# A change to a kernel

A Trainium2 kernel in raw Bass. Each change is traced through the code before it is run; then its result is given, and at the end why.

## The inputs

From the reference program:

~~~python
D_MODEL = 1024
BATCH = 1
SEQ = 1024
DEPTH = 1
DEC_BATCH = 8
DEC_SEQ = 8
PAST_LEN = 8192
PAGE_SIZE = 128
GDN_HEADS = 4
GDN_DK = 128
GDN_DV = 128
CONV_W = 4
GDN_CHUNK = 64
MLA_HEADS = 4
Q_LORA = 256
KV_LORA = 256
QK_NOPE = 128
QK_ROPE = 64
V_DIM = 128
ROPE_THETA = 10000.0
QBLK = 128
N_EXPERTS = 64
TOP_K = 8
N_GROUPS = 8
TOPK_GROUPS = 4
D_EXPERT = 256
D_SHARED = 256
ROUTED_SCALE = 2.5
EXPERT_BLOCK = 128
PLE_DIM = 256
EPS = 1e-6
GDN_QK_W = GDN_HEADS * GDN_DK
GDN_V_W = GDN_HEADS * GDN_DV
CONV_CH = 2 * GDN_QK_W + GDN_V_W
MLA_V_W = MLA_HEADS * V_DIM
MIX_WIDTH = GDN_V_W + MLA_V_W
MLA_Q_W = MLA_HEADS * (QK_NOPE + QK_ROPE)
MLA_SCALE = (QK_NOPE + QK_ROPE) ** -0.5
IN_SIZES = (CONV_CH, GDN_V_W, GDN_HEADS, GDN_HEADS, Q_LORA, KV_LORA, QK_ROPE)
IN_SPLITS = [int(s) for s in np.cumsum(IN_SIZES)[:-1]]
IN_WIDTH = int(sum(IN_SIZES))
kernel_name = 'hybrid_gdn_mla_moe_ple_step'
~~~

The reference program's inputs, by name, type and shape:

~~~text
x_prompt: float32 [1, 1024, 1024]
x_sample: float32 [8, 8, 1024]
p_prompt: float32 [1, 1, 1024, 256]
p_sample: float32 [1, 8, 8, 256]
cache_ckv: float32 [1, 640, 128, 256]
cache_krope: float32 [1, 640, 128, 64]
state_gdn: float32 [1, 8, 4, 128, 128]
state_conv: float32 [1, 8, 3, 1536]
page_table: int32 [8, 64]
g_mix: float32 [1, 1024]
w_in: float32 [1, 1024, 2632]
gdn_conv_w: float32 [1, 4, 1536]
gdn_a_log: float32 [1, 4]
gdn_dt_bias: float32 [1, 4]
gdn_norm: float32 [1, 128]
mla_g_q: float32 [1, 256]
mla_w_uq: float32 [1, 256, 768]
mla_g_kv: float32 [1, 256]
mla_w_uk: float32 [1, 256, 4, 128]
mla_w_uv: float32 [1, 256, 4, 128]
w_out: float32 [1, 1024, 1024]
g_ffn: float32 [1, 1024]
w_router: float32 [1, 1024, 64]
router_bias: float32 [1, 64]
w_exp_gate: float32 [1, 64, 1024, 256]
w_exp_up: float32 [1, 64, 1024, 256]
w_exp_down: float32 [1, 64, 256, 1024]
w_sh_gate: float32 [1, 1024, 256]
w_sh_up: float32 [1, 1024, 256]
w_sh_down: float32 [1, 256, 1024]
g_ple: float32 [1, 1024]
w_ple_gate: float32 [1, 1024, 1024]
w_ple_proj: float32 [1, 256, 1024]
g_final: float32 [1024]
~~~

## The kernel

This version passes the check below. Parts that the changes do not touch are left out, as marked.

~~~python
from collections import namedtuple
from contextlib import ExitStack
import numpy as np
import concourse.bass as bass
from concourse import mybir
F32 = mybir.dt.float32
I32 = mybir.dt.int32
ALU = mybir.AluOpType
ACT = mybir.ActivationFunctionType
AX_X = mybir.AxisListType.X
P = 128
D = 1024
KD = D // P
TP = 8
NT = TP + 1
SB, ST = 8, 8
SR = SB * ST
H = 4
DK = 128
CC = 3 * H
R = 256
RO = 64
ZW, LW, TW = H * DK, 2 * R, RO + 2 * H
NW = ZW + LW + TW
# ... lines 25 to 44 left out
Turn = namedtuple("Turn", "e g j u r tail more tails moved last is_static")
# ... lines 46 to 128 left out
def phase_gdn(nc, d):
# ... lines 130 to 138 left out
    with ExitStack() as st, Semaphores(nc) as s:
# ... lines 140 to 143 left out
        wn = early[:, 0:KD * NW].rearrange("p (k n) -> p k n", k=KD)
        wq = area[:, 0:KD * CC * P].rearrange("p (k n) -> p k n", k=KD)
        front = area[:, KD * CC * P:]
        g_bc, xb, un = (front[:, D * n:D * n + D] for n in range(3))
# ... lines 148 to 162 left out
        zb = c.sb("p2_z", [P, 2, ZW + 2 * H])
# ... lines 164 to 194 left out
        S = c.sb("p2_S", W4)
# ... lines 196 to 213 left out
        wn_in = [s.sem(f"p1_wn_in{n}") for n in range(2)]
# ... lines 215 to 262 left out
        dve_T = s.sem("p2_dve_T")
        dve_TT = s.sem("p2_dve_TT")
        dve_vn = s.sem("p2_dve_vn")
        dve_S = s.sem("p2_dve_S")
        dve_o_normed = s.sem("p2_dve_o_normed")
        act_softplus = s.sem("p2_act_softplus")
        act_roots = s.sem("p2_act_roots")
        act_egrow = s.sem("p2_act_egrow")
        act_decay = s.sem("p2_act_decay")
        act_kbT = s.sem("p2_act_kbT")
        act_W = s.sem("p2_act_W")
        act_nwT = s.sem("p2_act_nwT")
        act_vn = s.sem("p2_act_vn")
        act_o = s.sem("p2_act_o")
        act_o_root = s.sem("p2_act_o_root")
        act_oT = s.sem("p2_act_oT")
        pool_kb = s.sem("p2_pool_kb")
        pool_kd = s.sem("p2_pool_kd")
        pool_gate = s.sem("p2_pool_gate")
        pool_C = s.sem("p2_pool_C")
        pool_zeroed = s.sem("p2_pool_zeroed")
        s_turned_in = s.sem("p2_s_turned_in")
        s_turned_out = s.sem("p2_s_turned_out")
        s_state_pe = s.sem("p2_s_state_pe")
        s_state_dve = s.sem("p2_s_state_dve")
        s_state_kd = s.sem("p2_s_state_kd")
        STEPS = range(-2, TP + 2)
        def count(t):
            return 3 if t == TP else LV
        def done(t, l):
            return LV * t + l + 1
        def below_done(t, l):
            return (LV - 1) * t + l + 1
        def copied(t, l):
            return (LV - 1) * t + l
        def T(h):
            return X[:, 0, h]
        def TT(h):
            return X[:, 1, h]
        def even(ap, l):
            return ap.rearrange("p (b two n) -> p b two n", two=2, n=1 << l)[:, :, 0]
        def odd(ap, l):
            return ap.rearrange("p (b two n) -> p b two n", two=2, n=1 << l)[:, :, 1]
        def all_heads(ap, l, two):
            return ap.rearrange("p h (b two n) -> p (h b) two n", two=2, n=1 << l)[:, :, two]
        def tile(n):
            return n if 0 <= n <= TP else None
        with nc.Block() as block:
            @block.sync
            def _(sp):
                def load(p):
                    if p:
                        sp.wait_ge(u_ready, p)
                    sp.dma_start(xb[:], d["x"][p]).then_inc(x_in, 16)
                def store_latents(p):
                    sp.wait_ge(nat_out, 3 * p + 3)
                    sp.dma_start(d["nat"][p, :, ZW:ZW + LR], lat[:]).then_inc(nat_stored, 16)
                def store(t):
                    sp.wait_ge(act_oT, t + 1)
                    sp.dma_start(d["oT"][t, :, 0:H], oT[:]).then_inc(out_stored, 16)
                def load_ahead():
                    sp.wait_ge(nat_done, 3 * NT)
                    sp.wait_ge(u_ready, NT)
                    sp.wait_ge(nat_stored, 16 * NT)
                    at = early_parts(early)
                    sp.dma_start(pages[:], d["pages"]).then_inc(pages_in, 16)
                    for i, t in enumerate((TP, 0)):
                        sp.dma_start(at["lt"][:, i], d["nat"][t, :, ZW:ZW + LW + RO]).then_inc(ahead_in, 16)
                        sp.dma_start(at["cs"][:, i, 0], d["cos"][t]).then_inc(ahead_in, 16)
                        sp.dma_start(at["cs"][:, i, 1], d["sin"][t]).then_inc(ahead_in, 16)
                    for dst, src in ((at["gq"], d["g_q"].partition_broadcast(P)), (at["gkv"], d["g_kv"].partition_broadcast(P)),
                                     (at["w_uk"], d["w_uk"]), (at["w_uq"], d["w_uq"])):
                        sp.dma_start(dst, src).then_inc(ahead_in, 16)
                    sp.wait_ge(pages_in, 16)
                    kt, vt = cache_parts(area, 0)
                    ids = nc.values_load_multi_w_load_instructions(pages[0:1, 0:JJ * PCC], [mybir.EngineType.SP],
                                                                   min_val=0, max_val=d["cache"].shape[0] - 1)[1]
                    for n, page in enumerate(ids):
                        sp.dma_start(kt[:, n // PCC, n % PCC], d["cacheT"][page]).then_inc(chunk_in, 16)
                        sp.dma_start(vt[:, n // PCC, n % PCC], d["cache"][page]).then_inc(chunk_in, 16)
# ... lines 343 to 353 stand in the diff
                                 (dt_bc, d["dt_bias"].partition_broadcast(P)),
                                 (ea_bc, d["a_log"].partition_broadcast(P))):
                    sp.dma_start(dst[:], src).then_inc(consts_in, 16)
                sp.dma_start(sc[:], d["state_conv"]).then_inc(conv_state_in, 16)
                for k in STEPS:
                    p = tile(k + 2)
                    if p is not None:
                        store_latents(p)
                        if p + 2 <= TP:
                            load(p + 2)
                        if p == TP - 1:
                            sp.wait_ge(qkv_out, 3 * TP)
                            sp.dma_start(d["conv_p"], qx[:, :, P:P + 3]).then_inc(tails_stored, 16)
                        if p == TP:
                            sp.wait_ge(tails_ready, 1)
                            sp.dma_start(d["conv_s"], sc[:]).then_inc(tails_stored, 16)
                            sp.wait_ge(qkv_done, 3 * NT)
                            sp.dma_start(Ss, d["state"]).then_inc(state_in, 16)
                    if k >= 1:
                        store(k - 1)
                    if p == TP:
                        load_ahead()
                    if k == TP - 1:
                        sp.wait_ge(dve_S, TP)
                        sp.dma_start(d["gdn_p"], S[:]).then_inc(state_stored, 16)
                sp.wait_ge(s_state_dve, SB)
                sp.dma_start(d["gdn_s"], Ss).then_inc(state_stored, 16)
                sp.wait_ge(nat_stored, 16 * NT)
                sp.wait_ge(ahead_in, 16 * 10)
                sp.wait_ge(chunk_in, 16 * 2 * JJ * PCC)
                sp.wait_ge(tails_stored, 32)
                sp.wait_ge(out_stored, 16 * NT)
                sp.wait_ge(state_stored, 32)
            @block.tensor
            def _(pe):
                def heads(dst, lhs, rhs, **k):
                    for h in range(H):
                        i = pe.matmul(dst(h), lhs(h), rhs(h), **({"start": True, "stop": True} | k))
                    return i
                def turn_u(p, a):
                    pe.wait_ge(u_ready, p + 1)
                    if p:
                        pe.wait_ge(nat_out, 3 * p - 1 + a)
                    for n in range(4):
                        k = 4 * a + n
                        i = pe.transpose((psA, psB)[a][:, n * P:(n + 1) * P], un[:, k * P:(k + 1) * P], ident[:])
                    i.then_inc(u_turned, 1)
                def nat(p, n, first, last):
                    at, w = ((0, ZW), (ZW + LW, TW), (ZW, LW))[n]
                    bank = (psB, psA, psB)[n]
                    if first == 0:
                        pe.wait_ge(wn_in[min(n, 1)], 16)
                        if n == 0:
                            pe.wait_ge(qkv_out, 3 * p + 2)
                        if n == 1:
                            pe.wait_ge(qkv_out, 3 * p + 3)
                        if n == 2:
                            pe.wait_ge(nat_out, 3 * p + 1)
                    for k in range(first, last):
                        i = pe.matmul(bank[:, 0:w], uT[:, k], wn[:, k, at:at + w], start=(k == 0), stop=(k == KD - 1),
                                      skip_group_check=True)
                    if last == KD:
                        i.then_inc(nat_done, 1)
                def qkv(p, m):
                    n = m // 4
                    bank = (psA, psB, psA)[n]
                    if m == 0:
                        pe.wait_ge(uT_ready, 2 * p + 2)
                    if m == 8:
                        pe.wait_ge(qkv_out, 3 * p + 1)
                    if m % 4 == 0:
                        pe.wait_ge(wq_in[n], 16)
                    for k in range(KD):
                        i = pe.matmul(bank[:, m % 4 * P:(m % 4 + 1) * P], wq[:, k, m * P:(m + 1) * P], uT[:, k],
                                      start=(k == 0), stop=(k == KD - 1))
                    if m % 4 == 3:
                        i.then_inc(qkv_done, 1)
                def raw(t):
                    pe.wait_ge(y_ready, t + 1)
                    if t:
# ... lines 434 to 512 left out
                def tail(t):
# ... lines 514 to 543 left out
                for k in STEPS:
# ... lines 545 to 571 left out
                    if k >= 1:
                        tail(k - 1)
# ... lines 574 to 595 left out
            def _(act):
                def norm(p):
# ... lines 598 to 600 left out
                    act.activation(un[:], xb[:], ACT.Square, accum_out=ss[:])
# ... lines 602 to 609 left out
                def z_out(p):
# ... lines 611 to 613 left out
                    act.copy(zb[:, p % 2, 0:ZW], psB[:, 0:ZW]).then_inc(nat_out, 1)
                def rest_out(p):
# ... lines 616 to 618 left out
                    act.copy(zb[:, p % 2, ZW:ZW + 2 * H], psA[:, RO:RO + 2 * H]).then_inc(nat_out, 1)
# ... lines 620 to 625 left out
                def silu_z(p):
                    act.drain()
                    act.activation(zb[:, p % 2, 0:ZW], zb[:, p % 2, 0:ZW], ACT.Silu).then_inc(z_ready, 1)
                def gates(t):
                    act.wait_ge(dve_gates, t + 1)
                    act.activation(t0[:], zb[:, t % 2, ZW:ZW + H], ACT.Exp, scale=-1.0)
# ... lines 632 to 736 left out
            def _(dve):
                def norm(p):
# ... lines 739 to 741 left out
                    dve.scalar_tensor_tensor(un[:], xb[:], ss[:], g_bc[:], ALU.mult, ALU.mult).then_inc(u_ready, 1)
# ... lines 743 to 781 left out
                def gates_in(t):
                    dve.wait_ge(nat_out, 3 * t + 2)
                    dve.tensor_tensor(g[:], zb[:, t % 2, ZW + H:ZW + 2 * H], dt_bc[:], ALU.add)
# ... lines 785 to 873 left out
                def sample_core(t):
# ... lines 875 to 880 left out
                    for b in range(SB):
                        last = ST * (b + 1) - 1
                        dve.wait_ge(s_state_pe, b + 1)
                        for h in range(H):
                            i = dve.scalar_tensor_tensor(Ss[:, b, h], Ss[:, b, h], egrow[:, h, last:last + 1],
# ... lines 886 to 946 left out
            def _(pool):
# ... lines 948 to 972 left out
                def gated(t):
# ... lines 974 to 976 left out
                    pool.tensor_tensor(gate[:, t % 2], zb[:, t % 2, 0:ZW].rearrange("p (h n) -> p h n", h=H),
# ... lines 978 to 1010 left out
def phase_attention(nc, d):
# ... lines 1012 to 1044 left out
    with d["lent"], ExitStack() as st, Semaphores(nc) as s:
# ... lines 1046 to 1113 left out
        before = c.sb("at_before", [P, P])
# ... lines 1115 to 1281 left out
        with nc.Block() as block:
            @block.sync
            def _(sp):
                tile = lambda i: TP if i == 0 else i - 1
                def load_tile(i):
# ... lines 1287 to 1292 left out
                    sp.dma_start(lt[:, i % 2], d["nat"][tile(i), :, ZW:ZW + LW + RO]).then_inc(tile_in[i % 2], 16)
# ... lines 1294 to 1451 left out
            def _(pe):
# ... lines 1453 to 1729 left out
                def shared_in(t, first=0, last=KD):
# ... lines 1731 to 1735 left out
                    for k in range(first, last):
                        i = pe.matmul(psG, nT[:, k], w_sh[:, k], start=(k == 0), stop=(k == KD - 1), skip_group_check=True)
                    if last == KD:
# ... lines 1739 to 1955 left out
            def _(dve):
# ... lines 1957 to 2007 left out
                def row_max(n):
# ... lines 2009 to 2011 left out
                    last = psS[:, at + t * P:at + (t + 1) * P]
                    dve.tensor_tensor(last, last, causal[:], ALU.add)
# ... lines 2014 to 2323 left out
def phase_experts(nc, d):
# ... lines 2325 to 2334 left out
    with ExitStack() as st, Semaphores(nc) as s:
# ... lines 2336 to 2364 left out
        pT = c.ps("p8_pT", [P, KD, P])
# ... lines 2366 to 2382 left out
        turned_a = s.sem("p8_turned_a")
        turned_b = s.sem("p8_turned_b")
        xa_act = s.sem("p8_xa_act")
        xa_dve = s.sem("p8_xa_dve")
        xb_dve = s.sem("p8_xb_dve")
        gate_done = s.sem("p8_gate_done")
        up_done = s.sem("p8_up_done")
# ... lines 2390 to 2414 left out
        def turn_at(g, j):
# ... lines 2416 to 2420 left out
            return Turn(e=e, g=g, j=j, u=u, r=g * (n // 2) + j // 2, tail=0 if over else TAILS[j], more=0 if over else MORE_ROWS[j],
                        tails=g * sum(b > 0 for b in TAILS) + sum(b > 0 for b in TAILS[:j]),
                        moved=g * sum(moved[u::2]) + sum(moved[u:j:2]),
                        last=over, is_static=isinstance(g, int))
        def after(t, k):
            return turn_at(t.g, t.j + k)
# ... lines 2427 to 2434 left out
        def is_in(t, k):
            return not t.is_static or 0 <= t.e + k <= E
# ... lines 2437 to 2448 left out
        def add_y(pool, u, tail, sem):
# ... lines 2450 to 2453 left out
            if tail:
                pool.indirect_dma_start(d["acc"].rearrange("t p (q n) -> (t p q) n", q=P // tail),
                                        bass.IndirectOffsetOnAxis(ap=rows_y[:, u, 1:2], axis=0),
                                        yb[tail][:, u], None, bounds_check=NT * P * (P // tail) - 1, oob_is_err=False,
# ... lines 2458 to 2462 left out
        def turn_b(pe, u, b):
            for k in range(KD):
                i = pe.transpose(pTb(b)[:, k], xg[0:b, u, 1, k * P:(k + 1) * P], ident[0:b, 0:b])
            return i
# ... lines 2467 to 2486 left out
        with nc.Block() as block:
            @block.sync
            def _(sp):
                by_rank = d["table"].rearrange("(n e) two -> n e two", e=E)
                by_expert = d["table"].rearrange("(n e) two -> e n two", e=E)
                def expert(e):
                    return sp.value_load(order[0:1, bass.ds(e, 1)], min_val=0, max_val=E - 1)
                sp.dma_start(idx_raw[:, 0], by_rank[0:P]).then_inc(idx_in, 16)
                sp.dma_start(idx_raw[0:MAX_TAIL, 1], by_rank[P:P + MAX_TAIL]).then_inc(idx_in, 16)
                for e in range(2):
                    at = expert(e)
                    load_wg(sp, at, e, wg_in[e])
                    load_wu(sp, at, e, wu_in[e])
                    load_wd(sp, at, e, wd_in[e])
                sp.dma_start(lst[:], d["extra"].rearrange("p k -> (p k)").unsqueeze(0)).then_inc(lst_in, 16)
                sp.wait_ge(lst_in, 16)
                over_e = sp.value_load(lst[0:1, 0:1], min_val=0, max_val=E - 1)
                over_at = sp.value_load(lst[0:1, 1:2], min_val=0, max_val=SLOTS - P)
                sp.dma_start(idx_over[:], by_expert[over_e, bass.ds(over_at, P)]).then_inc(over_in, 16)
                def step(t):
                    if not is_in(t, 2):
                        return
                    at = expert(t.e + 2)
                    sp.wait_ge(gate_done, t.e + 1)
                    load_wg(sp, at, t.u, wg_in[t.u])
                    sp.wait_ge(up_done, t.e + 1)
                    load_wu(sp, at, t.u, wu_in[t.u])
                    if t.tail:
                        sp.wait_ge(yb_done, t.tails + 1)
                    else:
                        sp.wait_ge(ya_done, t.e + 1)
                    load_wd(sp, at, t.u, wd_in[t.u])
                turns_of(sp, step)
                sp.dma_start(ple["w_ple_gate"][:], d["w_ple_gate"]).then_inc(ple_in, 16)
                sp.wait_ge(ple_in, 16)
            @block.gpsimd
            def _(pool):
                pool.memset(zero[:], 0)
                pool.memset(xg[:], 0.0)
                pool.drain()
                for e in range(2):
                    pool.wait_ge(rows_ready, e + 1)
                    fetch(pool, e, MORE_ROWS[e], x_in[e])
                def gather(t, t2):
                    if t.tail:
                        pool.wait_ge(turned_b, t.tails + 1)
                    else:
                        pool.wait_ge(turned_a, t.e + 1)
                    pool.wait_ge(rows_ready, t2.e + 1)
                    pool.sem_inc(issuing, 1)
                    fetch(pool, t.u, t2.more, x_in[t.u])
                def add(t):
                    pool.wait_ge(rows_y_ready, t.e + 1)
                    pool.wait_ge(ya_out, t.e + 1)
                    if t.tail:
                        pool.wait_ge(yb_out, t.tails + 1)
                    if is_in(t, -1):
                        pool.wait_ge(y_added[1 - t.u], after(t, 1).moved)
                    pool.sem_inc(issuing, 1)
                    add_y(pool, t.u, t.tail, y_added[t.u])
                def step(t):
                    if is_in(t, 2):
                        gather(t, after(t, 2))
                    if is_in(t, -1):
                        add(after(t, -1))
                turns_of(pool, step)
                add(turn_at(NG_E, 0))
                for u in range(2):
                    pool.wait_ge(y_added[u], turn_at(NG_E, u).moved + (0 if u else 16))
            @block.tensor
            def _(pe):
                def turns(t):
                    pe.wait_ge(x_in[t.u], t.moved + (32 if t.tail else 16))
                    if is_in(t, -1):
                        pe.wait_ge(xb_dve, t.tails)
                    turn_a(pe, t.u).then_inc(turned_a, 1)
                def pT_free(t):
                    pe.wait_ge(xa_act, t.e + 1)
                    pe.wait_ge(xa_dve, t.e + 1)
                def products(t):
                    n = P + t.more
# ... lines 2568 to 2582 stand in the diff
                        pe.wait_ge(ya_out, t.e)
                    down_a(pe, t.u).then_inc(ya_done, 1)
                    if t.tail:
                        if not (t.is_static and t.e == 0):
                            pe.wait_ge(yb_out, t.tails)
                        down_b(pe, t.u, t.tail).then_inc(yb_done, 1)
                def turn_p(t, out):
                    for k in range(2):
                        i = pe.transpose(out[:, k], pt[:, t, k * P:(k + 1) * P], ident[:])
                    return i
                def project(n, bank):
                    for a in range(2):
                        cols = slice(512 * a, 512 * a + 512)
                        for k in range(2):
                            i = pe.matmul(pY[:, bank, cols], ple["pT"][:, n, k], ple["w_ple_proj"][:, k, cols],
                                          start=(k == 0), stop=(k == 1))
                    i.then_inc(p_projected, 1)
                for t in range(NT - 1):
                    i = turn_p(t, pY[:, t // 4].rearrange("p (t k n) -> p t k n", t=4, k=2)[:, t % 4])
                    if t % 4 == 3:
                        i.then_inc(p_turned, 1)
                turn_p(NT - 1, pT[:, 0:2]).then_inc(p_turned, 1)
                pe.wait_ge(idx_in, 32)
                pe.wait_ge(rowf_ready, 1)
                pe.transpose(pTt[0:E, 0:P], rowf[:, 0], ident[:])
                pe.transpose(pTt[0:E, P:2 * P], idx_raw[:, 0, :, 1].bitcast(F32), ident[:])
                pe.transpose(pTt[0:E, 2 * P:2 * P + MAX_TAIL], rowf[0:MAX_TAIL, 1], ident[0:MAX_TAIL, 0:MAX_TAIL])
                pe.transpose(pTt[0:E, 2 * P + MAX_TAIL:2 * P + 2 * MAX_TAIL], idx_raw[0:MAX_TAIL, 1, :, 1].bitcast(F32),
                             ident[0:MAX_TAIL, 0:MAX_TAIL]).then_inc(table_turned, 1)
                pe.wait_ge(tt_ready, 1)
                for n in range(6):
                    i = pe.matmul(pTp[:, E * n:E * n + E], tt[:, P * n:P * n + P], perm[:], start=True, stop=True)
                i.then_inc(permuted, 1)
                for n in range(FIRST):
                    pe.wait_ge(pT_ready, min(n + 1, 2))
                    if n >= 2:
                        pe.wait_ge(p_kept, n - 1)
                    project(n, n % 2)
                pe.wait_ge(pT_ready, 3)
                turns(turn_at(0, 0))
                pT_free(turn_at(0, 0))
                turn_b(pe, 0, TAILS[0]).then_inc(turned_b, 1)
# ... lines 2625 to 2631 stand in the diff
                end = turn_at(NG_E, 0)
                for n in range(FIRST, EARLY):
                    if n == FIRST:
                        pe.wait_ge(yb_out, end.tails)
                    if n == FIRST + 1:
                        pe.wait_ge(ya_out, end.e + 1)
                    if n >= FIRST + 2:
                        pe.wait_ge(p_kept, n - 1)
                    project(n, 1 - (n - FIRST) % 2)
            @block.scalar
            def _(act):
                def xa(t):
                    act.wait_ge(turned_a, t.e + 1)
# ... lines 2645 to 2651 stand in the diff
                    act.wait_ge(gate_done, t.e + 1)
# ... lines 2653 to 2658 stand in the diff
                    act.mul(y[:, t.u], pY[:, 0], w_a[:, bass.ds(t.e, 1)]).then_inc(ya_out, 1)
                for a in range(2):
                    act.wait_ge(p_turned, a + 1)
                    act.copy(ple["pT"][:, 4 * a:4 * a + 4].rearrange("p t k n -> p (t k n)"), pY[:, a]).then_inc(pT_ready, 1)
                act.wait_ge(p_turned, 3)
                act.copy(ple["pT"][:, NT - 1], pT[:, 0:2]).then_inc(pT_ready, 1)
                for n in range(FIRST):
                    act.wait_ge(p_projected, n + 1)
                    act.copy(ple["early"][:, n], pY[:, n % 2]).then_inc(p_kept, 1)
                xa(turn_at(0, 0))
                act.wait_ge(tables_ready, 1)
                turns_of(act, step)
            @block.vector
            def _(dve):
                def xa(t):
                    dve.wait_ge(turned_a, t.e + 1)
                    dve.tensor_copy(xT[:, t.u, 0:4, 0:P], pT[:, 0:4]).then_inc(xa_dve, 1)
                def xb(t):
                    dve.wait_ge(turned_b, t.tails + 1)
                    dve.tensor_copy(xT[:, t.u, :, P:P + t.tail], pTb(t.tail)).then_inc(xb_dve, 1)
                def rows_of(t):
                    i = dve.tensor_copy(rows[:, t.u, 0:1], rows_a[:, bass.ds(t.e, 1)])
                    if t.tail:
                        i = dve.tensor_copy(rows[0:t.tail, t.u, 1:2], rows_b[0:t.tail, bass.ds(t.e, 1)])
                    i.then_inc(rows_ready, 1)
                def step(t):
                    n = P + t.more
                    if t.is_static and t.e == E - 4:
                        dve.wait_ge(over_in, 16)
# ... lines 2688 to 2694 stand in the diff
                    dve.wait_ge(silu_done, t.e + 1)
                    dve.wait_ge(up_done, t.e + 1)
                    if is_in(t, -1):
                        if after(t, -1).tail:
                            dve.wait_ge(yb_done, t.tails)
# ... lines 2700 to 2707 stand in the diff
                        dve.wait_ge(y_added[t.u], t.moved)
                        dve.sem_inc(copying, 1)
                    i = dve.tensor_copy(rows_y[:, t.u, 0:1], rows_a[:, bass.ds(t.e, 1)])
                    if t.tail:
                        i = dve.tensor_copy(rows_y[:, t.u, 1:2], part_rows[t.tail][:, bass.ds(t.e, 1)])
                    i.then_inc(rows_y_ready, 1)
                    if t.tail:
                        dve.wait_ge(yb_done, t.tails + 1)
                        dve.tensor_scalar(yb[t.tail][:, t.u], pY[:, 1, 0:D * t.tail // P], w_b[t.tail][:, bass.ds(t.e, 1)], None,
                                          ALU.mult).then_inc(yb_out, 1)
                for j in range(len(TAILS)):
                    b, more = TAILS[j], MORE_ROWS[j]
                    for q in range(P // b if b else 0):
                        dve.memset(part[b * q:b * q + b, j:j + 1], float(q))
                    if more < b:
                        dve.tensor_reduce(beyond[:, 0:P // b], ident[:].rearrange("p (q n) -> p q n", n=b)[:, :, more:b], AX_X, ALU.add)
                        dve.drain()
                        for q in range(P // b):
                            dve.scalar_tensor_tensor(part[:, j:j + 1], beyond[:, q:q + 1], BIG, part[:, j:j + 1], ALU.mult, ALU.add)
                            dve.drain()
                dve.wait_ge(idx_in, 32)
                dve.tensor_copy(rowf[:, 0], idx_raw[:, 0, :, 0])
                dve.tensor_copy(rowf[0:MAX_TAIL, 1], idx_raw[0:MAX_TAIL, 1, :, 0]).then_inc(rowf_ready, 1)
                dve.wait_ge(table_turned, 1)
                dve.tensor_copy(tt[:, 0:2 * P], pTt[0:E, 0:2 * P])
                src = pTt[0:E, 2 * P:2 * P + 2 * MAX_TAIL].rearrange("p (a n) -> p a n", a=2)
                for at, b in ((2 * P, 64), (4 * P, 32)):
                    i = dve.tensor_copy(tt[:, at:at + 2 * P].rearrange("p (a q n) -> p a q n", a=2, n=b),
                                        bc(src[:, :, 0:b].unsqueeze(2), [E, 2, P // b, b]))
                i.then_inc(tt_ready, 1)
                dve.wait_ge(permuted, 1)
                dve.tensor_copy(rows_a[:, 0:E], pTp[:, 0:E])
                dve.tensor_copy(rows_b[:], pTp[0:MAX_TAIL, 2 * E:3 * E])
                dve.drain()
                for j in range(2):
                    rows_of(turn_at(0, j))
                dve.tensor_copy(w_a[:, 0:E], pTp[:, E:2 * E])
                for n, b in ((2, 64), (4, 32)):
                    for j in [j for j in range(len(TAILS)) if TAILS[j] == b]:
                        dve.tensor_scalar(part_rows[b][:].rearrange("p (g j) -> p j g", j=len(TAILS))[:, j],
                                          pTp[:, E * n:E * n + E].rearrange("p (g j) -> p j g", j=len(TAILS))[:, j],
                                          float(P // b), part[:, j:j + 1], ALU.mult, ALU.add)
                    i = dve.tensor_copy(w_b[b][:], pTp[:, E * (n + 1):E * (n + 2)])
                i.then_inc(tables_ready, 1)
                xa(turn_at(0, 0))
                xb(turn_at(0, 0))
                rows_of(turn_at(0, 2))
                turns_of(dve, step)
                for n in range(FIRST, EARLY):
                    dve.wait_ge(p_projected, n + 1)
                    dve.tensor_copy(ple["early"][:, n], pY[:, 1 - (n - FIRST) % 2]).then_inc(p_kept, 1)
        with nc.Block() as block:
            def further(eng, body):
                total = eng.value_load(lst[0:1, 2:3], min_val=0, max_val=MORE)
                with eng.If(total > 1):
                    with eng.Fori(1, MORE) as n:
                        with eng.If(total > n):
                            body(n)
            @block.sync
            def _(sp):
                by_expert = d["table"].rearrange("(n e) two -> e n two", e=E)
                def body(n):
                    e = sp.value_load(lst[0:1, bass.ds(n * 4, 1)], min_val=0, max_val=E - 1)
                    at = sp.value_load(lst[0:1, bass.ds(n * 4 + 1, 1)], min_val=0, max_val=SLOTS - P)
                    sp.wait_ge(f_done, n)
                    sp.dma_start(idx[:], by_expert[e, bass.ds(at, P)]).then_inc(f_load, 16)
                    load_wg(sp, e, 0, f_load)
                    load_wu(sp, e, 0, f_load)
                    load_wd(sp, e, 0, f_load)
                    sp.wait_ge(f_load, 64)
                    sp.sem_clear(f_load)
                    sp.sem_inc(f_in, 1)
                further(sp, body)
            @block.gpsimd
            def _(pool):
                def body(n):
                    pool.wait_ge(f_in, n)
                    pool.tensor_tensor(rows[:, 0, 0:1], idx[:, 0:1], zero[:], ALU.add)
                    pool.drain()
                    fetch(pool, 0, 0, f_rows)
# ... lines 2788 to 3035 left out
def layout(v):
    w = v['w_in'][0]
    at = np.cumsum([0, 3 * ZW, ZW, H, H, R, R, RO])
    qkv, z, b, a, cq, ckv, kr = (w[:, at[n]:at[n + 1]] for n in range(7))
    ck = v['cache_ckv'][0]
    ins = {
        "x": tile_rows(v['x_prompt'], v['x_sample']),
        "p": tile_rows(v['p_prompt'], v['p_sample']),
        "w_nat": rows_in(np.concatenate([z, cq, ckv, kr, b, a], 1)),
# ... lines 3045 to 3070 left out
def scratch():
    return {"nat": (NT, P, NW), "yT": (NT, P, CC, P), "oT": (NT, P, KD, P), "n2": (NT + 2, P, D), "acc": (NT + 2, P, D),
# ... lines 3073 to 3112 left out
~~~

## The check

Each version is built for the chip and then run in the instruction-level simulator with its race detector on. The run must end, and the outputs must be finite and agree with the reference within bounds. A version can fail by a data race, a semaphore race, a deadlock, NaN or inf, wrong values, a read of memory that it has not written, or a refusal by the build. The simulator fills memory that was never written with NaN and refuses most reads of bytes that still belong to an earlier tile.

## Change 1, to the kernel above

~~~diff
--- before.py
+++ after.py
@@ -343,11 +343,11 @@
                 load(0)
                 sp.dma_start(g_bc[:], d["g_mix"].partition_broadcast(P)).then_inc(p_consts_in, 16)
                 sp.dma_start(ident[:], d["ident"]).then_inc(p_consts_in, 16)
+                sp.dma_start(wn[:, :, 0:ZW], d["w_nat"][:, :, 0:ZW]).then_inc(wn_in[0], 16)
+                sp.dma_start(wn[:, :, ZW:NW], d["w_nat"][:, :, ZW:NW]).then_inc(wn_in[1], 16)
                 sp.dma_start(cw[:], d["conv_w"]).then_inc(p_consts_in, 16)
                 for n in range(3):
                     sp.dma_start(wq[:, :, 512 * n:512 * n + 512], d["w_qkv"][:, :, 512 * n:512 * n + 512]).then_inc(wq_in[n], 16)
-                sp.dma_start(wn[:, :, 0:ZW], d["w_nat"][:, :, 0:ZW]).then_inc(wn_in[0], 16)
-                sp.dma_start(wn[:, :, ZW:NW], d["w_nat"][:, :, ZW:NW]).then_inc(wn_in[1], 16)
                 load(1)
                 for dst, src in ((tri2, d["tri"]), (same2, d["same"]), (levels, d["levels"]),
                                  (rows_b, d["batch_rows"]), (norm_bc, d["gdn_norm"].partition_broadcast(P)),
@@ -2568,15 +2568,20 @@
                     pe.wait_ge(wg_in[t.u], t.r * 16 + 16)
                     if t.tail:
                         pe.wait_ge(xb_dve, t.tails + 1)
+                    else:
+                        pT_free(t)
                     if is_in(t, -1):
                         pe.wait_ge(h_ready, t.e)
                     hidden(pe, t.u, pG, wg, n).then_inc(gate_done, 1)
-                    if not t.last:
+                    if not t.last and after(t, 1).tail:
                         pT_free(after(t, 1))
                     pe.wait_ge(wu_in[t.u], t.r * 16 + 16)
                     hidden(pe, t.u, pU, wu, n).then_inc(up_done, 1)
-                    if not t.last and after(t, 1).tail:
-                        turn_b(pe, 1 - t.u, after(t, 1).tail).then_inc(turned_b, 1)
+                    if not t.last:
+                        if after(t, 1).tail:
+                            turn_b(pe, 1 - t.u, after(t, 1).tail).then_inc(turned_b, 1)
+                        else:
+                            turns(after(t, 1))
                     pe.wait_ge(h_ready, t.e + 1)
                     pe.wait_ge(wd_in[t.u], t.r * 16 + 16)
                     if is_in(t, -1):
@@ -2625,7 +2630,7 @@
                 pe.wait_ge(tables_ready, 1)
                 pe.wait_ge(p_kept, FIRST)
                 def step(t):
-                    if not t.last:
+                    if not t.last and after(t, 1).tail:
                         turns(after(t, 1))
                     products(t)
                 turns_of(pe, step)
@@ -2645,7 +2650,7 @@
                     act.copy(xT[:, t.u, 4:8, 0:P], pT[:, 4:8]).then_inc(xa_act, 1)
                 def step(t):
                     n = P + t.more
-                    if not t.last:
+                    if not t.last and after(t, 1).tail:
                         if is_in(t, -1):
                             act.wait_ge(up_done, t.e)
                         xa(after(t, 1))
@@ -2653,6 +2658,10 @@
                     if is_in(t, -1):
                         act.wait_ge(h_ready, t.e)
                     act.activation(sg[:, :, 0:n], pG[:, :, 0:n], ACT.Silu).then_inc(silu_done, 1)
+                    if not t.last and not after(t, 1).tail:
+                        if is_in(t, -1):
+                            act.wait_ge(up_done, t.e)
+                        xa(after(t, 1))
                     act.wait_ge(ya_done, t.e + 1)
                     if is_in(t, -2):
                         act.wait_ge(y_added[t.u], t.moved)
@@ -2688,7 +2697,7 @@
                         dve.tensor_copy(rows_a[:, E:E + 1], idx_over[:, 0:1])
                         dve.tensor_copy(w_a[:, E:E + 1], idx_over[:, 1:2].bitcast(F32))
                         dve.drain()
-                    if not t.last:
+                    if not t.last and after(t, 1).tail:
                         if is_in(t, -1):
                             dve.wait_ge(up_done, t.e)
                         xa(after(t, 1))
@@ -2700,8 +2709,11 @@
                         else:
                             dve.wait_ge(ya_done, t.e)
                     dve.tensor_tensor(hT[:, :, 0:n], sg[:, :, 0:n], pU[:, :, 0:n], ALU.mult).then_inc(h_ready, 1)
-                    if not t.last and after(t, 1).tail:
-                        xb(after(t, 1))
+                    if not t.last:
+                        if after(t, 1).tail:
+                            xb(after(t, 1))
+                        else:
+                            xa(after(t, 1))
                     if is_in(t, 3):
                         rows_of(after(t, 3))
                     if is_in(t, -2):
~~~

### Trace

**Step 1. Hunks in order.**
- SP, `phase_gdn`: the two `wn` loads (`wn_in[0]`, `wn_in[1]`) move ahead of `cw` (`p_consts_in`) and the three `wq` loads.
- PE `products`: a turn with no tail calls `pT_free(t)` before the gate product. The `pT_free(after(t, 1))` between gate and up runs only when the next turn has a tail. After up, either `turn_b` or the whole `turns(after(t, 1))` is issued. Touches `pT`, `turned_a`, `xa_act`, `xa_dve`.
- PE `step`: the early `turns(after(t, 1))` runs only for a next turn with a tail.
- ACT `step`: for a next turn without a tail, `xa` moves behind the Silu.
- DVE `step`: for such a turn, `xa` moves behind the `hT` product.

**Step 2. Loads in phase_gdn.** Does the order of the SP loads matter? None of the moved transfers has a wait, and `wn` and `wq` are views of `early` and `area`. Each wait is on its own semaphore: `pe.wait_ge(wn_in[min(n, 1)], 16)` and `pe.wait_ge(wq_in[n], 16)`. `p_consts_in` keeps three increments among the printed lines, in the same relative order, and no printed wait depends on what sits between them. Only arrival times change here.

**Step 3. Which turns have no tail?** `tail=0 if over else TAILS[j]`. The values of `TAILS` are left out. `TAILS[0]` is positive, since the prologue runs `turn_b(pe, 0, TAILS[0])`. Several lines deal with zero entries: `P // b if b else 0`, and `sum(b > 0 for b in TAILS)`, which would otherwise be a length. SP's branch `else: sp.wait_ge(ya_done, t.e + 1)` runs only where `is_in(t, 2)`, so never for the extra turn 64; it has a use only if some entry is zero. The printed lines therefore point to at least one zero in `TAILS`. The pattern repeats for each group g, so every run of zeros is followed by a turn with a tail, at the latest at the next group's j = 0. Both transitions, tail to none and none to tail, must be traced.

**Step 4. Tail turn t, next turn t+1 without tail.** PE: gate(t), up(t), then `turns(t+1)`. Can `turn_a(t+1)` overwrite `pT` before its readers finish? xa(t) was awaited by `pT_free(after(t-1, 1))` in step t-1. xb(t) is awaited by `xb_dve >= (t+1).tails`, which counts t's tail. Both readers are covered. Is xT complete for gate(t+1)? The new `else: pT_free(t)` waits for `xa_act` and `xa_dve` at t+2, exactly the copies of turn t+1. Closed.

**Step 5. Deadlock in that branch?** ACT step t waits for gate_done(t), runs Silu, then waits for `turned_a` t+2. PE issues that after up(t), needing only weights, `x_in` and `xb_dve`. DVE's product waits for silu_done and up_done(t) and raises `h_ready` before its xa(t+1), so PE's later `h_ready` wait is met. `x_in` for t+1 comes from `gather(t-1, t+1)`, needing turned(t-1) and `rows_ready` t+2, given by `rows_of` in DVE step t-2. No cycle forms.

**Step 6. Slot reuse in xT.** xa(t+1) writes slot 1-u, last read by up(t-1). ACT waits `up_done >= t.e`. DVE has already waited `up_done >= t.e + 1` before its product. Ordered on both engines.

**Step 7. Turn t without tail, next turn t+1 with tail.** Take a zero turn t, with t-1 before it. PE's queue reads: up(t-1), `turns(t)` writing `pT` and raising `turned_a` to t+1, `wait_ge(h_ready, t)`, `wd_in`, `ya_out >= t-1`, `down_a(t-1)`, and possibly `down_b(t-1)` after `yb_out`. Step t follows, and its first action, as t+1 has a tail, is `turns(after(t, 1))`: wait `x_in`, wait `xb_dve >= (t+1).tails`, then `turn_a(t+1)` into `pT`. Only afterwards does `products(t)` reach `else: pT_free(t)`.

What orders `turn_a(t+1)` behind the reads of `pT` in xa(t)? Before the change, step t-1 called `pT_free(after(t-1, 1))` unconditionally, so those reads were finished by then. Now that call is skipped because t has no tail, and the replacement stands one transpose burst too late.

**Step 8. Can another wait supply that edge?**
- `h_ready >= t` comes from the product in DVE step t-1. DVE's xa(t) now stands after that product: `xa(after(t, 1))` in the new else branch. It is not covered.
- `silu_done` of t-1 feeds the product, but ACT's xa(t) stands after that Silu too.
- `ya_out >= t-1` is raised by turn t-2's `act.mul`, which precedes xa(t) on ACT.
- `yb_out >= (t-1).tails` concerns tails before t-1.
- `xb_dve >= (t+1).tails` equals the tails up to t-1, as t has none. xb(t-1) precedes xa(t) on DVE.
- `x_in` for t+1 comes from `gather(t-1, t+1)`, which needs `turned_a` or `turned_b` of t-1 and `rows_ready >= t+2`. The latter is raised by `rows_of(t+1)` in DVE step t-2, before xa(t).
- `wd_in` for t-1 was loaded after turn t-3's work.

None includes `xa_act >= t+1` or `xa_dve >= t+1`. With t = 3, for example, if `TAILS[3]` were 0 and turn 4 had a tail: `turn_a(4)` would be issued with `h_ready >= 3`, `ya_out >= 2` and x_in met, while `xa_act >= 4` and `xa_dve >= 4` are checked after it.

**Step 9. What the missing edge does.** ACT's `act.copy(xT[:, t.u, 4:8, 0:P], pT[:, 4:8])` and DVE's `dve.tensor_copy(xT[:, t.u, 0:4, 0:P], pT[:, 0:4])` read the same 4 KiB per partition that the transposes of t+1 write. The Trainium skill's PSUM page says that a TensorE write meeting a ScalarE or VectorE read in one bank and quadrant is a collision that the hardware does not arbitrate. PE program order orders PE with itself only. Late copies would take turn t+1's rows into turn t's slot, but the unordered pair exists on every schedule.

**Step 10. Remaining places.** The extra turn 64 has no tail and no successor, so the transition of step 7 cannot start from it. Two zeros in a row are safe: `turns(t+1)` stands after up(t), behind `pT_free(t)`. The `pTb` write for a tail successor still waits in `pT_free(after(t, 1))`, which protects `turn_b(t+1)` but comes after `turn_a(t+1)`. Turn 0 keeps its explicit `pT_free`. No operand or engine placement is new.

**Step 11. Weighing.** Deadlock and count faults are closed by steps 4 to 6. The one open fault is the write of `pT` by `turn_a(t+1)` against the two xa(t) reads, wherever a turn without a tail precedes one with a tail. It rests on a zero in `TAILS`, whose values are left out but which several branches imply. The race detector is expected to report it before any value is compared.

Verdict before the run: it fails with a data race (chance of passing: 10 in 100).

### Result

The version failed with a data race.

~~~text
PsumBankConflict: PSUM bank conflict (core 0): DVE READ(p8_pT) and the earlier PE WRITE(p8_pT) both use PSUM bank 0, partitions 0-31, and nothing orders them: the earlier instruction is PE instruction #4836 and engine DVE is only synchronized with PE instructions through #4825.
Prior Instruction I-21118 :  PE Matmult out=[dt.float32@p8_pT_set+256:[[1024, 128], [1, 128]]] in=[dt.float32@kept_ident_set:[[128, 128], [1, 128]], dt.float32@p8_xg_set+256:[[4096, 128], [1, 128]]] start_tensor_calc=True stop_tensor_calc=True is_transpose=True tile_size=(128, 128) tile_position=(0, 0) 
Current Instruction I-23128 : DVE TensorCopy wait:S[p8_turned_a]>=2 out=[dt.float32@p8_xT_set+1536:[[3072, 128], [192, 4], [1, 128]]] in=[dt.float32@p8_pT_set:[[1024, 128], [1, 512]]]  update:S[p8_xa_dve]++1
~~~

## Trying a fix

Steps 7 to 9 found this fault. Threshold `p8_turned_a` >= 2 and slot-1 output offset 1536 make the DVE read xa of turn 1; PE #4836 writes `pT` from slot 0 for turn 2, while DVE knows PE through #4825. `pT_free(t)` must precede that burst.

~~~diff
--- before.py
+++ after.py
@@ -2569,6 +2569,4 @@
                     if t.tail:
                         pe.wait_ge(xb_dve, t.tails + 1)
-                    else:
-                        pT_free(t)
                     if is_in(t, -1):
                         pe.wait_ge(h_ready, t.e)
@@ -2631,4 +2629,6 @@
                 pe.wait_ge(p_kept, FIRST)
                 def step(t):
+                    if not t.tail:
+                        pT_free(t)
                     if not t.last and after(t, 1).tail:
                         turns(after(t, 1))
~~~

Both copies of a turn without a tail now finish before the next `turn_a`, and its gate product still follows the same waits. Those copies need only `turned_a` and products issued in PE step t-1, so no wait cycle appears. No count or allocation changes. Turn 64 keeps its wait. The left-out helpers and a second fault hidden behind the first race are the remaining risk, and it looks small. Chance of passing: 90 in 100.

The patched version passed the check.

The run confirms that the patch cures the race in simulation; it was not run on a chip. It gives up only the unordered overlap of `turn_a` with the previous copies; a second `pT_free(t)` could also be added directly before `turns` in the same branch, with the `else: pT_free(t)` of `products` kept, since a turn without a tail whose successor has none, and turn 64, do not enter that branch. The forecast's "need only `turned_a` and products issued in PE step t-1" is false: DVE's product also waits for `yb_done` or `ya_done` of turn t-2, already issued, so no cycle forms.

## Why change 1 failed

The rule, from the message, is that two engines using one PSUM bank and quadrant must be ordered. Before the change, `pT_free(after(t, 1))` stood between gate and up for every turn with a successor and supplied that order. ACT's read of `pT[:, 4:8]` lost it too, though the message names only DVE. The Trainium skill's PSUM page says such an overlap is not arbitrated, raises `PSUM_COLLISION` and corrupts reads.

The trace in hindsight. Steps 7 and 8 decided it, and their recounted values hold; the example in step 8 was hypothetical, and the message shows the same case at t = 1. Step 3 goes too far with "every run of zeros is followed by a turn with a tail": a run closing the last group would be followed by `turn_at(NG_E, 0)`, whose tail is 0. The finding does not need it. Step 3 also inferred a zero in the left-out `TAILS`; the result settles that turn 1 has no tail and turn 2 has one. Step 5's "needing only weights, `x_in` and `xb_dve`" omits the gate product's wait for `h_ready` >= t, which DVE step t-1 has met. The patched version keeps the moved loads of step 2 and passes, which supports that closure, and no second fault showed.

To carry over. When a buffer-free wait is made conditional or moved along with its producer, walk each transition between the two kinds of turn and check that the wait still stands before the next write of that buffer, not merely before the next use of the copied data.
